# Modulation matvec for the first four pieces: some weight units moved from VectorE to TensorE, with plain loads for the third piece

A Trainium2 kernel in raw Bass, reviewed for correctness before it was run.

## The reference

~~~python
import jax, jax.numpy as jnp
from jax import lax
import numpy as np
D_MODEL = 2048
BATCH = 1
SEQ = 256
DEPTH = 2
MIX = D_MODEL
HALF = MIX // 2
HEAD_DIM = 128
N_HEADS = HALF // HEAD_DIM
POOL_WINDOWS = (2, 4, 8, 16)
POOL_GROUPS = len(POOL_WINDOWS)
POOL_GW = HALF // POOL_GROUPS
MOBA_BLOCK = 256
MOBA_TOPK = 3
MOBA_Q_CHUNK = 64
DSA_TOPK_MAX = 256
DSA_IDX_HEADS = 8
DSA_IDX_DIM = 64
DSA_Q_CHUNK = 128
CONV_WIDTH = 31
N_EVEN = (DEPTH + 1) // 2
N_ODD = DEPTH // 2
EVEN_WIDTHS = (HALF, HALF, HALF, HALF, MIX)
EVEN_IN = 4 * HALF + MIX
ODD_WIDTHS = (HALF, HALF, HALF, DSA_IDX_HEADS * DSA_IDX_DIM, DSA_IDX_HEADS, DSA_IDX_DIM, HALF, HALF, MIX)
ODD_IN = 5 * HALF + DSA_IDX_HEADS * DSA_IDX_DIM + DSA_IDX_HEADS + DSA_IDX_DIM + MIX
EPS = 1e-6
NEG_INF = -1e30
kernel_name = 'hybrid_pool_moba_dsa_conformer_trunk'
def _offsets(widths):
    out, s = [], 0
    for w in widths[:-1]:
        s += w
        out.append(s)
    return out
def _rms(x, g):
    x32 = x.astype(jnp.float32)
    y = x32 * lax.rsqrt(jnp.mean(x32 * x32, axis=-1, keepdims=True) + EPS)
    return (y * g.astype(jnp.float32)).astype(x.dtype)
def _alibi_slopes(n):
    return jnp.exp2(-8.0 * jnp.arange(1, n + 1, dtype=jnp.float32) / n)
def _pool_mixer(u, pool_w, pool_scale):
    S = u.shape[1]
    u32 = u.astype(jnp.float32)
    cs = jnp.cumsum(u32, axis=1)
    t1 = jnp.arange(1, S + 1, dtype=jnp.float32)[None, :, None]
    outs = []
    for g, w in enumerate(POOL_WINDOWS):
        sl = slice(g * POOL_GW, (g + 1) * POOL_GW)
        csg = cs[:, :, sl]
        prev = jnp.pad(csg, ((0, 0), (w, 0), (0, 0)))[:, :S]
        mean = (csg - prev) / jnp.minimum(t1, float(w))
        outs.append(mean - u32[:, :, sl])
    d = jnp.stack(outs, axis=2).astype(u.dtype)
    y = jnp.einsum('bsgc,gcd->bsgd', d, pool_w).reshape(u.shape)
    return y * pool_scale
def _moba_attention(q, k, v):
    B_, S, H, Dh = q.shape
    nb = -(-S // MOBA_BLOCK)
    s_pad = nb * MOBA_BLOCK
    pad = ((0, 0), (0, s_pad - S), (0, 0), (0, 0))
    kb = jnp.pad(k, pad).reshape(B_, nb, MOBA_BLOCK, H, Dh).transpose(0, 3, 1, 2, 4)
    vb = jnp.pad(v, pad).reshape(B_, nb, MOBA_BLOCK, H, Dh).transpose(0, 3, 1, 2, 4)
    kmean = jnp.mean(kb.astype(jnp.float32), axis=3)
    n_sel = max(1, min(MOBA_TOPK, nb - 1))
    slopes = _alibi_slopes(H)[None, :, None, None]
    scale = Dh ** -0.5
    bi = jnp.arange(B_)[:, None, None, None]
    hi = jnp.arange(H)[None, :, None, None]
    blk_ids = jnp.arange(nb)
    in_blk = jnp.arange(MOBA_BLOCK)
    rank = jnp.arange(n_sel)
    def chunk(ci):
        t0 = ci * MOBA_Q_CHUNK
        tq = t0 + jnp.arange(MOBA_Q_CHUNK)
        qc = lax.dynamic_slice_in_dim(q, t0, MOBA_Q_CHUNK, axis=1).transpose(0, 2, 1, 3)
        qc32 = qc.astype(jnp.float32)
        own = t0 // MOBA_BLOCK
        k_own = lax.dynamic_index_in_dim(kb, own, axis=2, keepdims=False)
        v_own = lax.dynamic_index_in_dim(vb, own, axis=2, keepdims=False)
        dist_own = (tq[:, None] - (own * MOBA_BLOCK + in_blk)[None, :]).astype(jnp.float32)
        s_own = jnp.einsum('bhqd,bhkd->bhqk', qc32, k_own.astype(jnp.float32)) * scale - slopes * dist_own
        s_own = jnp.where(dist_own >= 0, s_own, NEG_INF)
        gsc = jnp.einsum('bhqd,bhnd->bhqn', qc32, kmean)
        gsc = jnp.where(blk_ids < own, gsc, NEG_INF)
        _, idx = lax.top_k(gsc, n_sel)
        valid = rank < own
        k_sel = kb[bi, hi, idx]
        v_sel = vb[bi, hi, idx]
        pos_sel = idx[..., None] * MOBA_BLOCK + in_blk
        dist_sel = (tq[None, None, :, None, None] - pos_sel).astype(jnp.float32)
        s_sel = jnp.einsum('bhqd,bhqrkd->bhqrk', qc32, k_sel.astype(jnp.float32)) * scale - slopes[..., None] * dist_sel
        s_sel = jnp.where(valid[:, None], s_sel, NEG_INF).reshape(B_, H, MOBA_Q_CHUNK, n_sel * MOBA_BLOCK)
        p = jax.nn.softmax(jnp.concatenate([s_own, s_sel], axis=-1), axis=-1)
        p_own = p[..., :MOBA_BLOCK]
        p_sel = p[..., MOBA_BLOCK:].reshape(B_, H, MOBA_Q_CHUNK, n_sel, MOBA_BLOCK)
        o = (jnp.einsum('bhqk,bhkd->bhqd', p_own, v_own.astype(jnp.float32))
             + jnp.einsum('bhqrk,bhqrkd->bhqd', p_sel, v_sel.astype(jnp.float32)))
        return o.astype(q.dtype).transpose(0, 2, 1, 3)
    out = lax.map(chunk, jnp.arange(S // MOBA_Q_CHUNK))
    return out.transpose(1, 0, 2, 3, 4).reshape(B_, S, H * Dh)
def _dsa_attention(q, k, v, qi, wi, ki):
    B_, S, H, Dh = q.shape
    n_sel = min(DSA_TOPK_MAX, S // 4)
    slopes = _alibi_slopes(H)[None, :, None, None]
    scale = Dh ** -0.5
    idx_scale = DSA_IDX_DIM ** -0.5
    bi = jnp.arange(B_)[:, None, None]
    pos = jnp.arange(S)
    def chunk(ci):
        t0 = ci * DSA_Q_CHUNK
        tq = t0 + jnp.arange(DSA_Q_CHUNK)
        qic = lax.dynamic_slice_in_dim(qi, t0, DSA_Q_CHUNK, axis=1).astype(jnp.float32)
        wic = lax.dynamic_slice_in_dim(wi, t0, DSA_Q_CHUNK, axis=1).astype(jnp.float32)
        logits = jax.nn.relu(jnp.einsum('bqhd,bsd->bqhs', qic, ki.astype(jnp.float32)) * idx_scale)
        score = jnp.einsum('bqh,bqhs->bqs', wic, logits)
        score = jnp.where(pos[None, None, :] <= tq[None, :, None], score, NEG_INF)
        _, idx = lax.top_k(score, n_sel)
        valid = idx <= tq[None, :, None]
        k_sel = k[bi, idx]
        v_sel = v[bi, idx]
        qc = lax.dynamic_slice_in_dim(q, t0, DSA_Q_CHUNK, axis=1).astype(jnp.float32)
        s = jnp.einsum('bqhd,bqkhd->bhqk', qc, k_sel.astype(jnp.float32)) * scale
        dist = (tq[None, :, None] - idx).astype(jnp.float32)[:, None]
        s = jnp.where(valid[:, None], s - slopes * dist, NEG_INF)
        p = jax.nn.softmax(s, axis=-1)
        o = jnp.einsum('bhqk,bqkhd->bqhd', p, v_sel.astype(jnp.float32))
        return o.astype(q.dtype)
    out = lax.map(chunk, jnp.arange(S // DSA_Q_CHUNK))
    return out.transpose(1, 0, 2, 3, 4).reshape(B_, S, H * Dh)
def _conv_module(a, b, conv_w, conv_b, ln_g, ln_b):
    u = a * jax.nn.sigmoid(b)
    y = lax.conv_general_dilated(u, conv_w[:, None, :].astype(u.dtype), window_strides=(1,),
                                 padding=[(CONV_WIDTH - 1, 0)],
                                 dimension_numbers=('NWC', 'WIO', 'NWC'),
                                 feature_group_count=HALF)
    y32 = (y + conv_b).astype(jnp.float32)
    mu = jnp.mean(y32, axis=-1, keepdims=True)
    var = jnp.mean(jnp.square(y32 - mu), axis=-1, keepdims=True)
    y32 = (y32 - mu) * lax.rsqrt(var + EPS) * ln_g.astype(jnp.float32) + ln_b.astype(jnp.float32)
    return jax.nn.silu(y32).astype(a.dtype)
def setup_inputs(seed: int = 0) -> dict:
    key = jax.random.key(seed)
    ks = jax.random.split(key, 18)
    f32 = jnp.float32
    def nrm(k, shape, s):
        return jax.random.normal(k, shape, f32) * s
    return {
        'x': nrm(ks[0], (BATCH, SEQ, D_MODEL), 1.0),
        'c': nrm(ks[1], (BATCH, D_MODEL), 1.0),
        'norm_g': 1.0 + nrm(ks[2], (DEPTH, D_MODEL), 0.02),
        'ada_w': nrm(ks[3], (DEPTH, D_MODEL, 3 * D_MODEL), 0.5 * D_MODEL ** -0.5),
        'ada_b': nrm(ks[4], (DEPTH, 3 * D_MODEL), 0.02),
        'w_out': nrm(ks[5], (DEPTH, MIX, D_MODEL), MIX ** -0.5),
        'ev_w_in': nrm(ks[6], (N_EVEN, D_MODEL, EVEN_IN), D_MODEL ** -0.5),
        'pool_w': nrm(ks[7], (N_EVEN, POOL_GROUPS, POOL_GW, POOL_GW), POOL_GW ** -0.5),
        'pool_scale': 1.0 + nrm(ks[8], (N_EVEN, HALF), 0.1),
        'moba_qn': 1.0 + nrm(ks[9], (N_EVEN, HEAD_DIM), 0.02),
        'moba_kn': 1.0 + nrm(ks[10], (N_EVEN, HEAD_DIM), 0.02),
        'od_w_in': nrm(ks[11], (N_ODD, D_MODEL, ODD_IN), D_MODEL ** -0.5),
        'dsa_qn': 1.0 + nrm(ks[12], (N_ODD, HEAD_DIM), 0.02),
        'dsa_kn': 1.0 + nrm(ks[13], (N_ODD, HEAD_DIM), 0.02),
        'conv_w': nrm(ks[14], (N_ODD, CONV_WIDTH, HALF), CONV_WIDTH ** -0.5),
        'conv_b': nrm(ks[15], (N_ODD, HALF), 0.02),
        'conv_ln_g': 1.0 + nrm(ks[16], (N_ODD, HALF), 0.02),
        'conv_ln_b': nrm(ks[17], (N_ODD, HALF), 0.02),
    }
def reference(x, c, norm_g, ada_w, ada_b, w_out, ev_w_in, pool_w, pool_scale, moba_qn, moba_kn,
              od_w_in, dsa_qn, dsa_kn, conv_w, conv_b, conv_ln_g, conv_ln_b):
    B_, S, _ = x.shape
    c_act = jax.nn.silu(c)
    for l in range(DEPTH):
        mod = c_act @ ada_w[l] + ada_b[l]
        shift, scl, gate_res = jnp.split(mod[:, None, :], 3, axis=-1)
        h = _rms(x, norm_g[l]) * (1.0 + scl) + shift
        if l % 2 == 0:
            e = l // 2
            z = h @ ev_w_in[e]
            u_a, q, k, v, g = jnp.split(z, _offsets(EVEN_WIDTHS), axis=-1)
            q = _rms(q.reshape(B_, S, N_HEADS, HEAD_DIM), moba_qn[e])
            k = _rms(k.reshape(B_, S, N_HEADS, HEAD_DIM), moba_kn[e])
            v = v.reshape(B_, S, N_HEADS, HEAD_DIM)
            y = jnp.concatenate([_pool_mixer(u_a, pool_w[e], pool_scale[e]),
                                 _moba_attention(q, k, v)], axis=-1)
        else:
            o = l // 2
            z = h @ od_w_in[o]
            q, k, v, qi, wi, ki, ga, gb, g = jnp.split(z, _offsets(ODD_WIDTHS), axis=-1)
            q = _rms(q.reshape(B_, S, N_HEADS, HEAD_DIM), dsa_qn[o])
            k = _rms(k.reshape(B_, S, N_HEADS, HEAD_DIM), dsa_kn[o])
            v = v.reshape(B_, S, N_HEADS, HEAD_DIM)
            qi = qi.reshape(B_, S, DSA_IDX_HEADS, DSA_IDX_DIM)
            wi = wi * (DSA_IDX_HEADS ** -0.5)
            y = jnp.concatenate([_dsa_attention(q, k, v, qi, wi, ki),
                                 _conv_module(ga, gb, conv_w[o], conv_b[o], conv_ln_g[o], conv_ln_b[o])], axis=-1)
        x = x + gate_res * ((y * jax.nn.silu(g)) @ w_out[l])
    return x
_drawn_inputs = setup_inputs
def setup_inputs(seed=0):
    import zlib
    import numpy as np
    out = dict(_drawn_inputs(seed))
    spreads = {}
    factors = {'norm_g': 5.089,
     'ada_b': 2.986,
     'pool_scale': 3.602,
     'moba_qn': 8.0,
     'moba_kn': 8.0,
     'dsa_qn': 8.0,
     'dsa_kn': 8.0,
     'conv_b': 8.0,
     'conv_ln_g': 8.0,
     'conv_ln_b': 8.0}
    for name, (base, spread) in spreads.items():
        noise = np.random.default_rng([zlib.crc32(name.encode()), seed]).standard_normal(out[name].shape)
        drawn = base * np.exp(spread * noise) if base else spread * noise
        out[name] = __import__('jax').numpy.asarray(drawn.astype(out[name].dtype))
    for name, factor in factors.items():
        out[name] = (out[name] * factor).astype(out[name].dtype)
    return out
~~~

## The kernel before

This version passed the check below.

Parts that the change does not touch are left out, as marked.

~~~python
from contextlib import ExitStack
import concourse.bass as bass
from concourse import mybir
F32 = mybir.dt.float32
F32R = mybir.dt.float32r
ALU = mybir.AluOpType
ACT = mybir.ActivationFunctionType
AX_X = mybir.AxisListType.X
P = 128
D_MODEL = 2048
SEQ = 256
HALF = D_MODEL // 2
KC = D_MODEL // P
HC = HALF // P
QT = SEQ // P
EPS = 1e-6
BIG = 2.56e32
NEG_INF = -1e30
DSA_SEL = SEQ // 4
IDX_HEADS = 8
IDX_DIM = 64
CONV_WIDTH = 31
PAD = CONV_WIDTH - 1
KEYS = P + SEQ
U0, Q0, V0, G0, O0 = 0, 8, 24, 32, 48
AB1, QI1, KW1, Q1, V1, G1, O1 = 64, 80, 84, 85, 101, 109, 125
N_SLABS = 141
AHEAD = 2
K0, K1 = Q0 + 8, Q1 + 8
PIECE = 1024
UNITS = D_MODEL // P
GROUP = 4
FIRST = 4 * UNITS
PIECES = [("h", 0, 0), ("h", 0, 1), ("h", 0, 2), ("h", 0, 3), ("h", 1, 0), ("h", 1, 1), ("gate", 0, 0),
          ("gate", 0, 1), ("h", 1, 2), ("h", 1, 3), ("gate", 1, 0), ("gate", 1, 1)]
UNIT_RATES = ((10, 34, 2), (34, 37, 1), (37, 38, 2), (38, 43, 1), (43, 44, 2), (44, 46, 1), (46, 57, 2),
              (57, 58, 1), (58, 61, 2), (61, 62, 1), (62, 70, 1), (70, 72, 2), (110, 111, 2), (112, 113, 2), (115, 117, 1), (121, 125, 1), (125, 132, 2))
H_PIECE = {0: (0, 1, 2, 3), 1: (4, 5, 8, 9)}
GATE = {0: 6, 1: 10}
WIDE = (12, 8)
UNSPLIT = WIDE[0]
RING = 12
TILES = KC
def wide_done(i):
    return 2 * (i + 1) + 4
C_C = 0
C_NORM = C_C + KC
C_ADAB = C_NORM + 2 * KC
C_PSC = C_ADAB + len(PIECES) * HC
C_QK = C_PSC + HC
C_CW = C_QK + 4
C_CB = C_CW + HC * CONV_WIDTH
C_LG = C_CB + HC
C_LB = C_LG + HC
N_PAR = C_LB + HC
def shift_col(layer, j):
    return HC * H_PIECE[layer][j // GROUP] + 4 * (j % GROUP // 2) + 2 + j % 2
def units_at(w):
    first = 4 * UNITS
    for w0, w1, rate in UNIT_RATES:
        if w0 <= w < w1:
            return first + rate * (w - w0), rate
        first += rate * (w1 - w0)
    return None, 0
def conv_plan():
    ops = [(2 * m + s, k) for m in range(HC // 2) for k in range(CONV_WIDTH) for s in range(2)]
    plan, n = {}, 0
    for w0, w1, taps in ((72, 86, 7), (86, 94, 8), (94, 98, 3), (98, 101, 8), (101, 102, 4), (102, 104, 7),
                         (104, 106, 4), (106, 110, 6)):
        for w in range(w0, w1):
            plan[w] = ops[n:n + taps]
            assert all(w > max(AB1 + 2 * j + 1, AB1 + WIDE[1] - 1) for j, _ in plan[w])
            n += taps
    assert n >= len(ops)
    return plan
def build(nc, xT, params, pool_w, w_slabs, ada_units, x1_dram, outT):
    ctx = ExitStack()
    with ctx:
        def sb(name, shape, dt=F32):
            return ctx.enter_context(nc.sbuf_tensor(name, shape, dt))
        def sem(name):
            return ctx.enter_context(nc.semaphore(name))
        raw = sb("raw", [P, 4, 8, P])
        whi = sb("whi", [P, 4, 8, P], F32R)
        wlo = sb("wlo", [P, 4, 8, P], F32R)
        ada = sb("ada", [P, 4, PIECE])
        acc = sb("acc", [P, 2, PIECE])
        hhi = sb("hhi", [P, KC, SEQ], F32R)
        hlo = sb("hlo", [P, KC, SEQ], F32R)
        with ExitStack() as early:
            pre = early.enter_context(nc.sbuf_tensor("pre", [P, RING - 4, PIECE], F32))
        both_g = sb("both_g", [P, KC, 2, SEQ], F32R)
        ghi, glo = both_g[:, :, 0, :], both_g[:, :, 1, :]
        X = sb("X", [P, KC, SEQ])
        V = sb("V", [P, QT, HALF])
        Y = sb("Y", [P, HC, SEQ])
        U = sb("U", [P, HC, PAD + SEQ])
        T = sb("T", [P, 2, SEQ])
        SG = sb("SG", [P, 2, SEQ])
        SP = sb("SP", [P, 2, KEYS])
        PTs = sb("PTs", [P, 2, KEYS])
        KD = sb("KD", [P, QT, P])
        D = sb("D", [P, KEYS])
        MK = sb("MK", [P, KEYS])
        DS = sb("DS", [P, 2, KEYS])
        ident = sb("ident", [P, P])
        ones = sb("ones", [P, P])
        QI = sb("QI", [P, IDX_HEADS // 2, SEQ])
        KW = sb("KW", [P, SEQ])
        KI = sb("KI", [P, SEQ])
        par = sb("par", [P, N_PAR])
        cact = sb("cact", [P, KC])
        tab = sb("tab", [P, 1])
        ctmp = sb("ctmp", [P, KC])
# ... lines 115 to 128 left out
        psum = [ctx.enter_context(nc.psum_tensor(f"bank{i}", [P, 512], F32)) for i in range(8)]
        Z, S, PT, O, M, XB = psum[0:2], psum[2:4], psum[4], psum[5], psum[6], psum[7]
        squares = SP[:, 0, 0:SEQ]
        VX = V[:].rearrange("p a (b t) -> p (a b) t", t=SEQ)
        KT = X[:, HC:2 * HC, :].rearrange("p a t -> p (a t)").rearrange("p (q n) -> p q n", q=QT)
        PW = V[:].rearrange("p a (b c) -> p (a b) c", c=512).rearrange("p g (k n) -> p g k n", k=2)
        poolA, poolB = (t[:].rearrange("p a b -> p (a b)")[:, 0:2 * (SEQ + 16)].rearrange("p (c t) -> p c t", c=2)
                        for t in (SP, PTs))
        par_in, pw_in = sem("par_in"), sem("pw_in")
        x_in = [sem(f"x_in{i}") for i in range(2)]
        raw_in = [sem(f"raw_in{i}") for i in range(4)]
        wide_in = [sem(f"wide_in{i}") for i in range(4)]
        ada_in = [sem(f"ada_in{i}") for i in range(RING)]
        hi_done = sem("hi_done")
        lo_done = sem("lo_done")
        pe_half = sem("pe_half")
        z_free = [sem(f"z_free{i}") for i in range(2)]
        ada_done = sem("ada_done")
        acc_zero = sem("acc_zero")
        mod_sum = sem("mod_sum")
        half_sum = sem("half_sum")
        mod_done = sem("mod_done")
        cexp = sem("cexp")
        const = sem("const")
        pool_self = sem("pool_self")
        dve_seq = sem("dve_seq")
        act_seq = sem("act_seq")
        sq_done = sem("sq_done")
        stat_done = sem("stat_done")
        var_ready = sem("var_ready")
        root_done = sem("root_done")
        diag_ready = sem("diag_ready")
        spread = sem("spread")
        rr_ready = sem("rr_ready")
        r_copied = sem("r_copied")
        q_read = sem("q_read")
        s_read = sem("s_read")
        xr_done = sem("xr_done")
        h_done = sem("h_done")
        hhi_done = sem("hhi_done")
# ... lines 169 to 190 left out
        N_TAPS = HC * CONV_WIDTH
# ... lines 192 to 198 left out
        def now(w, t):
            return w if t is None else w + 2 * t
        def unit_slot(n):
            return n % RING if n < FIRST else n % 4
        def unit_uses(n, t):
            uses = n // RING + 1 if n < FIRST else -(-FIRST // RING) + (n - FIRST) // 4 + 1
            return uses if t is None else uses + t
        def unit_at(n):
            slot = unit_slot(n)
            return ada[:, slot, :] if slot < 4 else pre[:, slot - 4, :]
# ... lines 209 to 213 left out
        def x_written(eng, layer, count):
            last = (O0, O1)[layer] + count - 1
            for w in (last - 1, last):
                eng.wait_ge(z_free[w % 2], w // 2 + 2)
        def wide(s):
# ... lines 219 to 227 left out
        def load_wide(eng, i):
            if i >= 4:
                eng.wait_ge(pe_half, wide_done(i - 4))
            eng.dma_start(wide_tiles(i), w_slabs[i:i + 1].rearrange("a p k n -> p (a k) n"))\
               .then_inc(wide_in[i % 4], 16)
        def sums(p, j):
            return M if p < 2 and j >= HC // 2 else O
        def load_slab(eng, w, t):
            for half in range(2):
                slot = half_slot(w, half)
                if w >= UNSPLIT + 2:
                    eng.wait_ge(lo_done, 2 * now(w, t) + half + 1)
                elif not half:
                    eng.wait_ge(pe_half, wide_done(w - 4))
                k0 = K0 if w < V0 else K1
                if k0 <= w < k0 + HC:
                    second = (w - k0) % 2
                    k = 8 * second + 4 * half
                    eng.dma_start(raw[:, slot].rearrange("p (a k) n -> p a (k n)", a=2),
                                  w_slabs[bass.ds(now(w - second, t), 2), :, k:k + 4, :]
                                  .rearrange("a p k n -> p a (k n)")).then_inc(raw_in[slot], 16)
                    continue
                eng.dma_start(raw[:, slot], w_slabs[bass.ds(now(w, t), 1), :, 8 * half:8 * half + 8, :]
                              .rearrange("a p k n -> p (a k) n")).then_inc(raw_in[slot], 16)
        @block.sync
        def _(sp):
            sp.sem_inc(lo_done, 4 + 2 * UNSPLIT)
            sp.sem_inc(ada_done, 4)
            sp.dma_start(par[:], params).then_inc(par_in, 16)
            def load_units(n, count, t):
                for u in range(count):
                    unit = n + u if t is None else n + u + 4 * t
                    if n >= FIRST:
                        sp.wait_ge(ada_done, unit + 1)
                    elif unit >= RING:
                        sp.wait_ge(ada_done, unit - RING + 5)
                    sp.dma_start(unit_at(n + u), ada_units[bass.ds(unit, 1)].rearrange("a p n -> p (a n)"))\
                      .then_inc(ada_in[unit_slot(n + u)], 16)
            def load_halves(p, first, last):
                for n in range(first, last):
                    unit, half, u = UNITS * p + n, n // 8, n % 8
                    sp.wait_ge(ada_done, unit - RING + 5)
                    sp.dma_start(unit_at(unit).rearrange("p (a n) -> p a n", a=2),
                                 ada_units[UNITS * p + 2 * u:UNITS * p + 2 * u + 2, :,
                                           PIECE // 2 * half:PIECE // 2 * (half + 1)]
                                 .rearrange("a p n -> p a n")).then_inc(ada_in[unit_slot(unit)], 16)
            load_units(0, 4, None)
            for part in range(2):
                sp.dma_start(X[:, HC * part:HC * (part + 1), :], xT[:, HC * part:HC * (part + 1), :])\
                  .then_inc(x_in[part], 16)
            load_units(4, UNITS - 4, None)
            load_wide(sp, 0)
            load_units(UNITS, 3, None)
            load_wide(sp, 1)
            load_units(UNITS + 3, 4, None)
            load_wide(sp, 2)
            load_units(UNITS + 7, 9, None)
            load_wide(sp, 3)
            for i, first, last in ((4, 0, 3), (5, 3, 8), (6, 8, 11), (7, 11, 13), (8, 13, 16)):
                load_halves(2, first, last)
                load_wide(sp, i)
            for i, first, last in ((9, 0, 8), (10, 8, 12), (11, 12, 16)):
                load_units(3 * UNITS + first, last - first, None)
                load_wide(sp, i)
            def step(w, t):
                load_slab(sp, w + AHEAD, t)
                load_units(*units_at(w), t)
            for w0, w1 in ((10, 14), (14, 22), (22, 34), (34, 48), (48, 62), (62, 72),
                           (72, 91), (91, 99), (99, 110), (110, 125), (125, 131),
                           (131, 132), (132, N_SLABS - AHEAD)):
                if w0 in (10, 34, 48, 62, 110, 131):
                    for w in range(w0, w1):
                        step(w, None)
                else:
                    run(sp, w0, w1, step)
            for j in range(KC - 4, KC):
                w = O1 + j
                sp.wait_ge(z_free[w % 2], w // 2 + 2)
                sp.dma_start(outT[:, j:j + 1, :], X[:, j:j + 1, :]).then_inc(last_store, 16)
            sp.wait_ge(last_store, 4 * 16)
        @block.gpsimd
        def _(pool):
            n = [0]
            def own(ins):
                n[0] += 1
                ins.then_inc(pool_self, 1)
                pool.wait_ge(pool_self, n[0])
            pool.memset(acc[:, 0, :], 0.0).then_inc(acc_zero, 1)
            pool.memset(acc[:, 1, :], 0.0).then_inc(acc_zero, 1)
            pool.memset(tab[:], 1.0).then_inc(const, 1)
            pool.memset(ones[:], 1.0).then_inc(const, 1)
            own(pool.memset(ident[:], 0.0))
            pool.affine_select(out=ident[:], in_=ident[:], compare_op=ALU.not_equal, fill=1.0, base=0,
                               pattern=[[-1, P]], channel_multiplier=1).then_inc(const, 1)
            pool.memset(U[:, :, 0:PAD], 0.0).then_inc(const, 1)
            pool.iota(rc[:], pattern=[[1, 16]], base=1, channel_multiplier=0,
                      allow_small_or_imprecise_dtypes=True).then_inc(const, 1)
            for c0, c1, q0 in ((0, P, 0), (P, KEYS, P)):
                own(pool.iota(D[:, c0:c1], pattern=[[1, c1 - c0]], base=-q0, channel_multiplier=-1,
                              allow_small_or_imprecise_dtypes=True))
                own(pool.affine_select(out=D[:, c0:c1], in_=D[:, c0:c1], compare_op=ALU.is_ge, fill=-BIG,
                                       base=q0, pattern=[[-1, c1 - c0]], channel_multiplier=1))
            def clear(piece):
                pool.wait_ge(mod_sum, piece - 1)
                pool.memset(acc[:, piece % 2, :], 0.0).then_inc(acc_zero, 1)
            def q_stats(w):
                squared = T[:, w % 2, :]
# ... lines 335 to 418 left out
        def _(act):
# ... lines 420 to 442 left out
            def full_h(chunks):
                for j in chunks:
                    col = shift_col(0, j)
                    act.wait_ge(xr_done, j + 1)
                    act.activation(X[:, j, :], X[:, j, :], ACT.Identity, bias=mod[:, col:col + 1])\
                       .then_inc(h_done, 1)
                    act.wait_ge(h_done, j + 1)
                    act.activation(hhi[:, j, :], X[:, j, :], ACT.Copy).then_inc(hhi_done, 1)
            def upper_h(layer, chunks):
                for j in chunks:
                    col = shift_col(layer, j)
                    act.wait_ge(xr_done, KC * layer + j + 1)
                    act.activation(hhi[:, j, :], X[:, j, :], ACT.Identity, bias=mod[:, col:col + 1])\
                        .then_inc(hhi_done, 1)
# ... lines 457 to 721 left out
        def _(pe):
            for b in range(2):
                pe.sem_inc(z_free[b], 1)
            mm = nc.tensor.matmul
            def keep_warm(count, out=PT[:, 0:P]):
                for _ in range(count):
                    mm(out, ones[:], ident[:], start=True, stop=True)
            def slab(w, t, ahi, alo, gated_last=None, between=None):
                out = Z[w % 2][:, 0:SEQ]
                pe.wait_ge(z_free[w % 2], bank_uses(w, t) + 1)
                for half in range(2):
                    s = half_slot(w, half)
                    pe.wait_ge(lo_done, 2 * now(w, t) + half + 1 + 4)
                    for k in range(8):
# ... lines 736 to 741 left out
                        if between is not None and c < KC - 1:
                            between(c)
                    last.then_inc(pe_half, 1)
            def slab_both(w, t, gated_last=None, between=None):
                out = Z[w % 2]
                pe.wait_ge(z_free[w % 2], bank_uses(w, t) + 1)
                for half in range(2):
                    s = half_slot(w, half)
                    pe.wait_ge(lo_done, 2 * now(w, t) + half + 1 + 4)
                    for k in range(8):
                        c = 8 * half + k
                        if gated_last is not None and c >= KC - 2:
                            pe.wait_ge(glo_done, gated_last - KC + c + 1)
                        if c:
                            mm(out[:, 0:SEQ], wlo[:, s, k, :], ghi[:, c, :], start=False, stop=False,
                               skip_group_check=True)
                        last = mm(out[:], whi[:, s, k, :], flat(both_g[:, c]), start=(c == 0), stop=(c == KC - 1),
                                  skip_group_check=True)
                        if c == 0:
                            mm(out[:, 0:SEQ], wlo[:, s, k, :], ghi[:, c, :], start=False, stop=False,
                               skip_group_check=True)
                        if between is not None and c < KC - 1:
                            between(c)
                    last.then_inc(pe_half, 1)
            def wide_chunk(layer, w0, c):
                count = WIDE[layer]
                pe.wait_ge(hhi_done, KC * layer + c + 1)
                for s in range(count):
                    half, k = (count * c + s) // 8, (count * c + s) % 8
                    slot = half_slot(w0, half)
                    if s == 0 or k == 0:
                        pe.wait_ge(lo_done, 2 * w0 + half + 1 + 4)
                    mm(wide(s), whi[:, slot, k, :], hhi[:, c, :], start=(c == 0 and s % 2 == 0), stop=False,
                       skip_group_check=True)
                    mm(wide(s), wlo[:, slot, k, :], hhi[:, c, :], start=False, stop=False, skip_group_check=True)
                pe.wait_ge(hlo_done, KC * layer + c + 1)
                for s in range(count):
                    half, k = (count * c + s) // 8, (count * c + s) % 8
                    last = mm(wide(s), whi[:, half_slot(w0, half), k, :], hlo[:, c, :], start=False,
                              stop=(c == KC - 1), skip_group_check=True)
                    if k == 7:
                        last.then_inc(pe_half, 1)
            def unsplit_chunk(c):
                pe.wait_ge(h_done, c + 1)
                for s in range(WIDE[0]):
                    i, k = (WIDE[0] * c + s) // TILES, (WIDE[0] * c + s) % TILES
                    if s == 0 or k == 0:
                        pe.wait_ge(wide_in[i % 4], 16 * (i // 4 + 1))
                    last = mm(wide(s), wide_tiles(i)[:, k, :], X[:, c, :], start=(c == 0 and s % 2 == 0),
                              stop=(c == KC - 1), skip_group_check=True)
                    if k % 8 == 7:
                        last.then_inc(pe_half, 1)
            def slab_h(w, t):
                slab(w, t, hhi, hlo)
            def slab_g(w, t):
                slab(w, t, ghi, glo)
            def by_token(bank, chunk, first, last):
                for q in range(QT):
                    ins = mm(bank[:, q:q + 1], chunk[:, q * P:(q + 1) * P], ones[:, 0:1],
                             start=(first and q == 0), stop=last, skip_group_check=True)
                return ins
            def x_stat(i, runtime=None):
                pe.wait_ge(sq_done, (i if runtime is None else runtime) + 1)
                by_token(M, T[:, i % 2, :], i % KC == 0, i % KC == KC - 1).then_inc(stat_done, 1)
            def spread_token(i):
                pe.wait_ge(diag_ready, i + 1)
                for q in range(QT):
                    ins = mm(XB[:, q * P:(q + 1) * P], ones[:], KD[:, q, :], start=True, stop=True)
                ins.then_inc(spread, 1)
            def reduce_part(p, j, half=False):
                if j == 0 and not half:
                    pe.wait_ge(ada_done, UNITS * (p + 1) + 4)
                    if p >= 1:
                        pe.wait_ge(mod_done, p)
                    if p >= 6:
                        pe.wait_ge(o_copied, HC if p < 10 else 2 * HC)
                ins = mm(sums(p, j)[:, j:j + 1], acc[:, p % 2, j * P:(j + 1) * P], ones[:, 0:1], start=True, stop=True)
                if j == HC - 1:
                    ins.then_inc(mod_sum, 1)
                return ins
            def reduce_piece(p):
                for j in range(HC):
                    reduce_part(p, j)
            def with_piece(p):
                return lambda c: c < HC and reduce_part(p, c)
            def qk_stats(w, t, q0):
                pe.wait_ge(z_free[w % 2], bank_uses(w, t) + 2)
# ... lines 829 to 832 left out
            def pool_product(g):
# ... lines 834 to 842 left out
                ins.then_inc(pool_mm, 1)
            def slab_v(w, v0, keys=False):
                pair, second = (w - v0) // 2, (w - v0) % 2
                b = (v0 + pair) % 2
# ... lines 847 to 849 left out
                for half in range(2):
                    s = half_slot(w, half)
                    pe.wait_ge(lo_done, 2 * w + half + 1 + 4)
                    for k in range(4):
# ... lines 854 to 858 left out
                        for q in range(QT):
# ... lines 860 to 865 left out
                            last = mm(out, hhi[:, c, tokens], lower, start=False, stop=(c == KC - 1),
                                      skip_group_check=True)
                    last.then_inc(pe_half, 1)
            def attend(layer, v0, w):
                i = w - v0 - 3
# ... lines 871 to 890 left out
                if 0 <= i - 1 < HC:
# ... lines 892 to 897 left out
                    for keys in range(0, KEYS, P):
                        ins = nc.tensor.transpose(PT[:, keys:keys + P], SP[:, a % 2, keys:keys + P], ident[:])
                    ins.then_inc(pt_done, 1)
                if 0 <= i - 2 < HC:
# ... lines 902 to 904 left out
                    pe.wait_ge(z_free[b], (v0 + 1 - b) // 2 + 1 + 2 * (h // 4 + 1))
                    pe.wait_ge(mod_done, 6 if layer == 0 else 10)
                    if a:
                        pe.wait_ge(o_copied, a)
                    mm(O[:, 0:SEQ], V[:, 0, h * P:(h + 1) * P], PTs[:, a % 2, 0:SEQ], start=True, stop=False)
                    mm(O[:, P:SEQ], V[:, 1, h * P:(h + 1) * P], PTs[:, a % 2, SEQ:KEYS],
                       start=False, stop=True).then_inc(pv_done, 1)
            def logits(hh):
                c, p0 = hh // 2, IDX_DIM * (hh % 2)
# ... lines 914 to 918 left out
                    pe.wait_ge(ki_in, 16)
                if hh >= 2:
                    pe.wait_ge(relu, hh - 1)
                mm(S[hh % 2][:, 0:P], QI[p0:p0 + IDX_DIM, c, 0:P], keys[p0:p0 + IDX_DIM, 0:P],
                   start=True, stop=True)
                mm(S[hh % 2][:, P:KEYS], QI[p0:p0 + IDX_DIM, c, P:SEQ], keys[p0:p0 + IDX_DIM, :],
                   start=True, stop=True).then_inc(logit, 1)
            pe.wait_ge(const, 3)
            for i in range(KC):
                x_stat(i)
            spread_token(0)
            def warm_until(units, last):
                for u in range(units, last + 1):
                    pe.wait_ge(ada_done, u + 4)
                    keep_warm(4, O[:, SEQ:SEQ + P])
            halved = (2, 3)
            def reduce_half(p, half):
                pe.wait_ge(ada_done, UNITS * p + 8 * (half + 1) + 4 if p in halved else UNITS * (p + 1) + 4)
                if not half and p:
                    pe.wait_ge(mod_done, p)
                for j in range(4 * half, 4 * half + 4):
                    ins = reduce_part(p, j, half=True)
                if not half:
                    ins.then_inc(half_sum, 1)
            for c in range(12):
                p = c // GROUP
                if c % GROUP == 0 and p not in halved:
                    if p:
                        warm_until(UNITS + 13, UNITS + 15)
                    else:
                        warm_until(11, 15)
                    reduce_half(p, 0)
                    reduce_half(p, 1)
                if c % GROUP == GROUP - 1 and p + 1 in halved:
                    reduce_half(p + 1, 0)
                if c % GROUP == 1 and p in halved:
                    reduce_half(p, 1)
                unsplit_chunk(c)
            unsplit_chunk(12)
            unsplit_chunk(13)
            pe.wait_ge(ada_done, UNITS * 4 + 4)
            for j in range(4, HC):
                reduce_part(3, j)
            keep_warm(6, M[:, 0:P])
            unsplit_chunk(14)
            unsplit_chunk(15)
            def slab_stat(q0):
                def step(w, t):
                    slab_h(w, t)
                    qk_stats(w - 1, t, q0)
                return step
            slab_h(12, None)
            for i in range(4):
                pe.wait_ge(q_read, i + 1)
                for q in range(QT):
                    ins = mm(M[:, q * KC + i:q * KC + i + 1], (T, SG)[i // 2][:, i % 2, q * P:(q + 1) * P],
                             ones[:, 0:1], start=True, stop=True)
                ins.then_inc(qk_stat, 1)
            slab_h(13, None)
# ... lines 978 to 981 left out
            for w in range(K0, V0):
                slab_v(w, K0, keys=True)
                if w == K0:
                    qk_stats(w - 1, None, Q0)
# ... lines 986 to 999 left out
            run(pe, 37, 42, slab_h)
            slab(42, None, hhi, hlo, between=with_piece(6))
            run(pe, 43, O0, slab_h)
            pe.wait_ge(glo_done, KC - 2)
# ... lines 1004 to 1055 left out
            run(pe, 117, 124, slab_h)
            slab(124, None, hhi, hlo, between=with_piece(10))
            pe.wait_ge(glo_done, 2 * KC - 2)
            slab_both(125, None, 2 * KC)
            run(pe, 126, 133, slab_both)
            slab_both(133, None, between=with_piece(11))
            run(pe, 134, N_SLABS, slab_both)
        @block.vector
        def _(dve):
# ... lines 1065 to 1070 left out
            def lo(w, t, halves=(0, 1)):
                for half in halves:
                    s = half_slot(w, half)
                    dve.wait_ge(hi_done, 2 * now(w, t) + half + 1)
                    dve.tensor_tensor(wlo[:, s], raw[:, s], whi[:, s].bitcast(F32), ALU.subtract)\
                        .then_inc(lo_done, 1)
            def add_units(first, count, t):
                for u in range(count):
                    unit = first + u if t is None else first + u + 4 * t
                    p = first // UNITS
                    k = unit - UNITS * p
                    dve.wait_ge(ada_in[unit_slot(first + u)], 16 * unit_uses(first + u, t))
                    dve.wait_ge(ada_done, unit + 4)
                    dve.scalar_tensor_tensor(acc[:, p % 2, :], unit_at(first + u), cact[:, bass.ds(k, 1)],
                                             acc[:, p % 2, :], ALU.mult, ALU.add).then_inc(ada_done, 1)
            def units(w, t):
                first, count = units_at(w)
                if count:
                    if t is None and first % UNITS == 0:
                        dve.wait_ge(acc_zero, first // UNITS + 1)
                    add_units(first, count, t)
            def half_units(first, count):
                for unit in range(first, first + count):
                    u, p, half = unit % UNITS, unit // UNITS, PIECE // 2
                    out = acc[:, p % 2, PIECE // 2 * (u // 8):PIECE // 2 * (u // 8 + 1)]
                    k = 2 * (u % 8)
                    dve.wait_ge(ada_in[unit_slot(unit)], 16 * unit_uses(unit, None))
                    dve.wait_ge(ada_done, unit + 4)
                    seq(dve.scalar_tensor_tensor(out, unit_at(unit)[:, 0:half], cact[:, k:k + 1], out,
                                                 ALU.mult, ALU.add))
                    settle()
                    dve.scalar_tensor_tensor(out, unit_at(unit)[:, half:], cact[:, k + 1:k + 2], out,
                                             ALU.mult, ALU.add).then_inc(ada_done, 1)
            def keep_cols(p, c0, c1):
                return dve.tensor_tensor(mod[:, p * HC + c0:p * HC + c1], sums(p, c0)[:, c0:c1],
                                         par[:, C_ADAB + p * HC + c0:C_ADAB + p * HC + c1], ALU.add)
            def keep_piece(p, first=0):
                dve.wait_ge(mod_sum, p + 1)
                keep_cols(p, first, HC).then_inc(mod_done, 1)
            def gain_cols(layer, g, h0, h1):
                p, j = H_PIECE[layer][g], GROUP * g + 2 * h0
                col = C_NORM + KC * layer + j
                scales = mod[:, p * HC + 4 * h0:p * HC + 4 * h1].rearrange("p (h c) -> p h c", c=4)[:, :, 0:2]
# ... lines 1114 to 1116 left out
            def make_gain(layer, g, h0=0):
                dve.wait_ge(mod_done, H_PIECE[layer][g] + 1)
                gain_cols(layer, g, h0, 2).then_inc(gain_ready, 1)
            def rsqrt(i, cols, src, count, keys=None):
                a, s, r, y = (st[:, k, 0:cols] for k in (0, 1, 2, 3))
                if keys is not None:
                    parts = a.rearrange("p (q n) -> p q n", q=QT)
                    seq(dve.tensor_scalar(parts[:, :, HC:KC], keys, 1.0 / count, EPS, ALU.mult, ALU.add))
# ... lines 1125 to 1141 left out
            def norm_x(layer, j):
                if layer or j % GROUP >= 2:
                    dve.wait_ge(gain_ready, 4 * layer + j // GROUP + 1)
                if layer and j % 4 == 0:
                    dve.wait_ge(store[j // 4], 16)
                factors = (DS[:, 0, 0:SEQ], XB[:, 0:SEQ])[layer]
                dve.scalar_tensor_tensor(X[:, j, :], X[:, j, :], hgain[:, j:j + 1], factors,
                                         ALU.mult, ALU.mult).then_inc(xr_done, 1)
            def lower_h(layer, j):
                col = shift_col(layer, j)
                dve.wait_ge(xr_done, KC * layer + j + 1)
                dve.wait_ge(hhi_done, KC * layer + j + 1)
                if layer == 0:
# ... lines 1155 to 1264 left out
            def conv(w):
                for j, k in plan.get(w, ()):
                    wcol = C_CW + j * CONV_WIDTH + k
                    if k == 0:
                        dve.wait_ge(u_done, max(4, j + 1))
                        ins = dve.tensor_scalar(Y[:, j, :], U[:, j, 0:SEQ], par[:, wcol:wcol + 1],
                                                par[:, C_CB + j:C_CB + j + 1], ALU.mult, ALU.add)
# ... lines 1272 to 1281 left out
            settle()
            seq(dve.tensor_tensor(cact[:], ctmp[:], par[:, C_C:C_C + KC], ALU.mult))
            dve.wait_ge(const, 5)
            seq(dve.reciprocal(rc[:], rc[:]))
            settle()
            def first_half(p):
                dve.wait_ge(half_sum, p + 1)
                seq(keep_cols(p, 0, 4))
                settle()
                seq(gain_cols(0, p, 0, 1))
                settle()
                norm_x(0, GROUP * p)
                norm_x(0, GROUP * p + 1)
            def second_half(p):
                keep_piece(p, first=4)
                make_gain(0, p, h0=1)
                norm_x(0, GROUP * p + 2)
                norm_x(0, GROUP * p + 3)
            dve.wait_ge(acc_zero, 1)
            add_units(0, 11, None)
            dve.wait_ge(stat_done, KC)
            rsqrt(0, QT, M[:, 0:QT], D_MODEL)
            token_diag()
            add_units(11, 5, None)
            dve.wait_ge(r_copied, 1)
            first_half(0)
            second_half(0)
            dve.wait_ge(acc_zero, 2)
            add_units(UNITS, 16, None)
            dve.wait_ge(acc_zero, 3)
            first_half(1)
            second_half(1)
            half_units(2 * UNITS, 8)
            half_units(2 * UNITS + 8, 1)
            first_half(2)
            half_units(2 * UNITS + 9, 7)
            dve.wait_ge(acc_zero, 4)
            half_units(48, 1)
            second_half(2)
            half_units(49, 7)
            half_units(56, 1)
            for j in range(6):
                lower_h(0, j)
            first_half(3)
            half_units(57, 7)
            second_half(3)
            for j in range(6, 14):
                lower_h(0, j)
            lower_h(0, 14)
            lower_h(0, 15)
            def plain(w, t):
                lo(w + AHEAD, t, (0,))
                units(w, t)
                lo(w + AHEAD, t, (1,))
            plain(10, None)
            plain(11, None)
            plain(12, None)
            dve.wait_ge(z_free[0], WIDE[0] // 2 + 1)
            pool_branch(0)
            plain(13, None)
            dve.wait_ge(z_free[1], WIDE[0] // 2 + 1)
            pool_branch(1)
            run(dve, 14, 16, plain)
            plain(16, None)
            dve.wait_ge(s_read, 4)
# ... lines 1347 to 1400 left out
            split_gated(O0 - 1, None, G0, 0)
            dve.wait_ge(mod_done, GATE[0] + 1)
            dve.wait_ge(xr_in[0], 16)
            step_o(O0, 0)(48, None)
# ... lines 1405 to 1409 left out
            for w in range(52, 56):
                step_o(O0, 0)(w, None)
            dve.wait_ge(mod_done, GATE[0] + 2)
            dve.wait_ge(xr_in[2], 16)
            step_o(O0, 0)(56, None)
# ... lines 1415 to 1536 left out
            for half in range(2):
# ... lines 1538 to 1541 left out
                if half:
                    lo(w0 + AHEAD, None)
                    keep_piece(11)
                dve.wait_ge(mod_done, GATE[1] + half + 1)
                if half:
                    add_x(w0, None, O1, 1)
# ... lines 1548 to 1554 left out
def kernel(**inputs):
# ... lines 1556 to 1575 left out
    def by_token(v):
        return v.reshape(HC // 2, 2, P, KC, P).transpose(0, 2, 3, 1, 4).reshape(HC // 2, P, 2, KC, P)\
            .transpose(0, 2, 1, 3, 4).reshape(HC, P, KC, P)
    def wide(first):
        return first.transpose(2, 0, 1, 3).reshape(len(first), KC, P, P).transpose(0, 2, 1, 3)
    w_slabs = np.concatenate([wide(w_slabs[:WIDE[0]]), w_slabs[WIDE[0]:V0], by_token(w_slabs[V0:G0]), w_slabs[G0:AB1],
# ... lines 1582 to 1610 left out
    args = [nc.dram_tensor(name, a.shape, F32, kind="ExternalInput").ap() for name, a in arrays.items()]
    args.append(nc.dram_tensor("x1_dram", (P, KC, SEQ), F32, kind="Internal").ap())
    args.append(nc.dram_tensor("outT", (P, KC, SEQ), F32, kind="ExternalOutput").ap())
# ... lines 1614 to 1618 left out
~~~

## The change

VectorE forms `acc += unit * cact` for every modulation weight unit, and TensorE then sums `acc` over the partitions. The change gives units 31, 47, 55 and 63 to TensorE, which multiplies the unit directly by a `cact` column into the PSUM columns where the partition sum of `acc` is later accumulated. The third piece returns to whole-row units, so its rearranging DMA is dropped. The `reduce_half` reductions and the new products are placed inside the wide-slab chunks so that TensorE fills its waits, and `ada_done` is topped up from TensorE so that later counts stay as they were.

~~~diff
--- before.py
+++ after.py
@@ -39,9 +39,12 @@
 GATE = {0: 6, 1: 10}
 WIDE = (12, 8)
 UNSPLIT = WIDE[0]
 RING = 12
+ON_PE = (31, 47, 55, 63)
 TILES = KC
+def added(unit):
+    return unit - sum(3 * UNITS <= u < unit < FIRST for u in ON_PE)
 def wide_done(i):
     return 2 * (i + 1) + 4
 C_C = 0
 C_NORM = C_C + KC
@@ -146,8 +149,9 @@
         ada_done = sem("ada_done")
         acc_zero = sem("acc_zero")
         mod_sum = sem("mod_sum")
         half_sum = sem("half_sum")
+        pe_added = sem("pe_added")
         mod_done = sem("mod_done")
         cexp = sem("cexp")
         const = sem("const")
         pool_self = sem("pool_self")
@@ -253,25 +257,23 @@
         def _(sp):
             sp.sem_inc(lo_done, 4 + 2 * UNSPLIT)
             sp.sem_inc(ada_done, 4)
             sp.dma_start(par[:], params).then_inc(par_in, 16)
+            def slot_free(unit):
+                last = unit - RING
+                if last in ON_PE:
+                    sp.wait_ge(pe_added, ON_PE.index(last) + 1)
+                elif last >= 0:
+                    sp.wait_ge(ada_done, added(last) + 5)
             def load_units(n, count, t):
                 for u in range(count):
                     unit = n + u if t is None else n + u + 4 * t
                     if n >= FIRST:
                         sp.wait_ge(ada_done, unit + 1)
-                    elif unit >= RING:
-                        sp.wait_ge(ada_done, unit - RING + 5)
+                    else:
+                        slot_free(unit)
                     sp.dma_start(unit_at(n + u), ada_units[bass.ds(unit, 1)].rearrange("a p n -> p (a n)"))\
                       .then_inc(ada_in[unit_slot(n + u)], 16)
-            def load_halves(p, first, last):
-                for n in range(first, last):
-                    unit, half, u = UNITS * p + n, n // 8, n % 8
-                    sp.wait_ge(ada_done, unit - RING + 5)
-                    sp.dma_start(unit_at(unit).rearrange("p (a n) -> p a n", a=2),
-                                 ada_units[UNITS * p + 2 * u:UNITS * p + 2 * u + 2, :,
-                                           PIECE // 2 * half:PIECE // 2 * (half + 1)]
-                                 .rearrange("a p n -> p a n")).then_inc(ada_in[unit_slot(unit)], 16)
             load_units(0, 4, None)
             for part in range(2):
                 sp.dma_start(X[:, HC * part:HC * (part + 1), :], xT[:, HC * part:HC * (part + 1), :])\
                   .then_inc(x_in[part], 16)
@@ -283,9 +285,9 @@
             load_wide(sp, 2)
             load_units(UNITS + 7, 9, None)
             load_wide(sp, 3)
             for i, first, last in ((4, 0, 3), (5, 3, 8), (6, 8, 11), (7, 11, 13), (8, 13, 16)):
-                load_halves(2, first, last)
+                load_units(2 * UNITS + first, last - first, None)
                 load_wide(sp, i)
             for i, first, last in ((9, 0, 8), (10, 8, 12), (11, 12, 16)):
                 load_units(3 * UNITS + first, last - first, None)
                 load_wide(sp, i)
@@ -780,11 +782,13 @@
                     last = mm(wide(s), whi[:, half_slot(w0, half), k, :], hlo[:, c, :], start=False,
                               stop=(c == KC - 1), skip_group_check=True)
                     if k == 7:
                         last.then_inc(pe_half, 1)
-            def unsplit_chunk(c):
+            def unsplit_chunk(c, at=None, between=None):
                 pe.wait_ge(h_done, c + 1)
                 for s in range(WIDE[0]):
+                    if s == at:
+                        between()
                     i, k = (WIDE[0] * c + s) // TILES, (WIDE[0] * c + s) % TILES
                     if s == 0 or k == 0:
                         pe.wait_ge(wide_in[i % 4], 16 * (i // 4 + 1))
                     last = mm(wide(s), wide_tiles(i)[:, k, :], X[:, c, :], start=(c == 0 and s % 2 == 0),
@@ -930,37 +934,90 @@
             def warm_until(units, last):
                 for u in range(units, last + 1):
                     pe.wait_ge(ada_done, u + 4)
                     keep_warm(4, O[:, SEQ:SEQ + P])
-            halved = (2, 3)
+            def add_unit(unit):
+                p, n = unit // UNITS, unit % UNITS
+                pe.wait_ge(ada_in[unit_slot(unit)], 16 * unit_uses(unit, None))
+                if p < 3:
+                    for j in range(HC):
+                        ins = mm(sums(p, j)[:, j:j + 1], unit_at(unit)[:, j * P:(j + 1) * P], cact[:, n:n + 1],
+                                 start=j == 0 or p < 2 and j == HC // 2, stop=False, skip_group_check=True)
+                else:
+                    half, k = n // 8, 2 * (n % 8)
+                    for i in range(HC):
+                        j = 4 * half + i % 4
+                        ins = mm(sums(p, j)[:, j:j + 1], unit_at(unit)[:, i * P:(i + 1) * P],
+                                 cact[:, k + i // 4:k + i // 4 + 1], start=i == 0, stop=False, skip_group_check=True)
+                ins.then_inc(pe_added, 1)
+            def reduce_column(p, j):
+                return mm(sums(p, j)[:, j:j + 1], acc[:, p % 2, j * P:(j + 1) * P], ones[:, 0:1],
+                          start=p == 0 and j % (HC // 2) == 0, stop=True,
+                          skip_group_check=True)
+            def reduce_whole(p):
+                pe.wait_ge(ada_done, UNITS * (p + 1) - p + 4)
+                for j in range(HC // 2):
+                    ins = reduce_column(p, j)
+                    if p and j == 0:
+                        ins.then_inc(ada_done, 1)
+                ins.then_inc(half_sum, 1)
+                for _ in range(3):
+                    mm(M[:, SEQ:SEQ + P], ones[:], ident[:], start=False, stop=True, skip_group_check=True)
+                for j in range(HC // 2, HC):
+                    ins = reduce_column(p, j)
+                ins.then_inc(mod_sum, 1)
+                pe.wait_ge(xr_done, GROUP * p + 1)
+                keep_warm(3, O[:, SEQ:SEQ + P])
+            def reduce_third():
+                pe.wait_ge(ada_done, 3 * UNITS - 1 + 4)
+                for j in range(HC):
+                    ins = reduce_column(2, j)
+                    if j == 0:
+                        ins.then_inc(ada_done, 1)
+                    if j == HC // 2 - 1:
+                        ins.then_inc(half_sum, 1)
+                ins.then_inc(mod_sum, 1)
+                keep_warm(4, M[:, SEQ:SEQ + P])
+            def unit_47():
+                pe.wait_ge(mod_done, 2)
+                add_unit(47)
             def reduce_half(p, half):
-                pe.wait_ge(ada_done, UNITS * p + 8 * (half + 1) + 4 if p in halved else UNITS * (p + 1) + 4)
-                if not half and p:
+                last = max(u for u in range(UNITS * p + 8 * half, UNITS * p + 8 * half + 8) if u not in ON_PE)
+                pe.wait_ge(ada_done, added(last) + 5)
+                if not half:
                     pe.wait_ge(mod_done, p)
                 for j in range(4 * half, 4 * half + 4):
-                    ins = reduce_part(p, j, half=True)
-                if not half:
-                    ins.then_inc(half_sum, 1)
-            for c in range(12):
-                p = c // GROUP
-                if c % GROUP == 0 and p not in halved:
-                    if p:
-                        warm_until(UNITS + 13, UNITS + 15)
-                    else:
-                        warm_until(11, 15)
-                    reduce_half(p, 0)
-                    reduce_half(p, 1)
-                if c % GROUP == GROUP - 1 and p + 1 in halved:
-                    reduce_half(p + 1, 0)
-                if c % GROUP == 1 and p in halved:
-                    reduce_half(p, 1)
-                unsplit_chunk(c)
-            unsplit_chunk(12)
-            unsplit_chunk(13)
-            pe.wait_ge(ada_done, UNITS * 4 + 4)
-            for j in range(4, HC):
-                reduce_part(3, j)
-            keep_warm(6, M[:, 0:P])
+                    ins = reduce_column(p, j)
+                    if p == 3 and j == 4:
+                        ins.then_inc(ada_done, 2)
+                ins.then_inc(mod_sum if half else half_sum, 1)
+            def unit_55():
+                pe.wait_ge(mod_done, 3)
+                add_unit(55)
+            def unit_63():
+                pe.wait_ge(xr_done, 3 * GROUP + 1)
+                add_unit(63)
+            def unit_31():
+                pe.wait_ge(mod_done, 1)
+                add_unit(31)
+            warm_until(11, 15)
+            reduce_whole(0)
+            unsplit_chunk(0)
+            unsplit_chunk(1)
+            unsplit_chunk(2)
+            unsplit_chunk(3, 10, unit_31)
+            reduce_whole(1)
+            unsplit_chunk(4)
+            unsplit_chunk(5)
+            unsplit_chunk(6)
+            unsplit_chunk(7, 9, unit_47)
+            reduce_third()
+            unsplit_chunk(8)
+            unsplit_chunk(9)
+            unsplit_chunk(10, 9, unit_55)
+            unsplit_chunk(11, 7, lambda: reduce_half(3, 0))
+            unsplit_chunk(12, 9, unit_63)
+            unsplit_chunk(13, 9, lambda: reduce_half(3, 1))
             unsplit_chunk(14)
             unsplit_chunk(15)
             def slab_stat(q0):
                 def step(w, t):
@@ -1090,13 +1147,15 @@
                         dve.wait_ge(acc_zero, first // UNITS + 1)
                     add_units(first, count, t)
             def half_units(first, count):
                 for unit in range(first, first + count):
+                    if unit in ON_PE:
+                        continue
                     u, p, half = unit % UNITS, unit // UNITS, PIECE // 2
                     out = acc[:, p % 2, PIECE // 2 * (u // 8):PIECE // 2 * (u // 8 + 1)]
                     k = 2 * (u % 8)
                     dve.wait_ge(ada_in[unit_slot(unit)], 16 * unit_uses(unit, None))
-                    dve.wait_ge(ada_done, unit + 4)
+                    dve.wait_ge(ada_done, added(unit) + 4)
                     seq(dve.scalar_tensor_tensor(out, unit_at(unit)[:, 0:half], cact[:, k:k + 1], out,
                                                  ALU.mult, ALU.add))
                     settle()
                     dve.scalar_tensor_tensor(out, unit_at(unit)[:, half:], cact[:, k + 1:k + 2], out,
@@ -1306,30 +1365,25 @@
             dve.wait_ge(r_copied, 1)
             first_half(0)
             second_half(0)
             dve.wait_ge(acc_zero, 2)
-            add_units(UNITS, 16, None)
+            add_units(UNITS, 15, None)
             dve.wait_ge(acc_zero, 3)
             first_half(1)
             second_half(1)
-            half_units(2 * UNITS, 8)
-            half_units(2 * UNITS + 8, 1)
-            first_half(2)
-            half_units(2 * UNITS + 9, 7)
+            add_units(2 * UNITS, 15, None)
             dve.wait_ge(acc_zero, 4)
             half_units(48, 1)
+            dve.wait_ge(mod_sum, 3)
+            first_half(2)
             second_half(2)
             half_units(49, 7)
             half_units(56, 1)
-            for j in range(6):
-                lower_h(0, j)
             first_half(3)
             half_units(57, 7)
             second_half(3)
-            for j in range(6, 14):
+            for j in range(KC):
                 lower_h(0, j)
-            lower_h(0, 14)
-            lower_h(0, 15)
             def plain(w, t):
                 lo(w + AHEAD, t, (0,))
                 units(w, t)
                 lo(w + AHEAD, t, (1,))
~~~

## The check

The check is the build for the chip, then a run in the instruction-level simulator with its race detector on. The run must end, and the outputs must be finite and agree with the reference within bounds. The ways it can end:

A. it passes
B. a data race: two accesses to the same memory (SBUF, PSUM or DRAM) that nothing orders, a PSUM bank conflict among them
C. a semaphore race: a wait that different increments can meet, or an increment or clear that is not ordered with a wait and can change what the wait sees
D. deadlock or hang: instructions wait on each other for ever, whether the build finds the cycle, the simulator stops, or the run times out
E. NaN or inf turns up in an output or on the way
F. wrong values: finite, but they differ from the reference by more than the check allows
G. a read of memory that was never written or still holds another tile's data, or an access out of bounds
H. the build refuses the kernel: no space, an operand or instruction that the hardware rules do not allow, or a check of the builder such as low-precision accumulation
I. the chip stops the program with an error

## The review, before the run

**`ada_done` counts.** SP seeds 4.
- VectorE's unit 30 brings the count to 35. `reduce_whole(1)` waits for 32-1+4 = 35 and its first column adds 1. Unit 32 waits for 36.
- Unit 46 gives 51. `reduce_third` waits for 51 and adds 1. Unit 48 waits for `added(48) + 4` = 52.
- Unit 54 gives 59, which `reduce_half(3, 0)` and unit 56 (55+4) both wait for.
- Unit 62 gives 66. `reduce_half(3, 1)` waits for 66 and adds 2. Unit 64 waits for 68, the old number.

Each TensorE increment follows a wait on VectorE's last one, and VectorE waits before its next. The two incrementing engines are therefore totally ordered.

**Ring slots.**
- Unit 43 overwrites unit 31 (slot 7) after `pe_added` 1, and unit 59 overwrites unit 47 after `pe_added` 2.
- Unit 44 waits for 37, which is unit 32 done. Unit 60 waits for 53, which is unit 48 done.
- Unit 67 reuses slot 3 of unit 63 and waits for 68. That value comes only from a matmul issued after `add_unit(63)`.
- Units 64 to 66 wait for 65 to 67, which is late enough for units 60 to 62.
- `ada_in` targets for the TensorE units are 3, 4, 5 and 6 uses of slots 7, 11, 7 and 3, and these match `unit_uses`.
- `both_g` appears to reuse `pre`. Its writes come from gated slabs, long after unit 55 is read.

**PSUM written bits.**
- `add_unit(31)` starts O at j=0 and M at j=4, and `reduce_column` then adds with `start=False`.
- The three warm matmuls in M between the halves use `start=False` at columns 256 to 383. They leave the bits of columns 4 to 7 alone and land on bits that an earlier start cleared.
- `keep_warm` into O (`start=True`) runs only before piece 0's sum is opened or after the piece's O columns are finished.
- Unit 47 to `reduce_third`, 55 to `reduce_half(3, 0)` and 63 to `reduce_half(3, 1)` have only `wide(s)` matmuls between them. Those already had to avoid O and M in the passing version.
- Unit 63's start clears bits of columns 0 to 3, which are already reduced and read.

**Bank conflicts.**
- VectorE reads O for pieces 0 and 1 while TensorE writes M. TensorE returns to O after `xr_done` `GROUP * p + 1`, which follows that read and its `settle()`.
- M is written again only after `mod_done` 1 or 2.
- For piece 2 both halves lie in O. The new `dve.wait_ge(mod_sum, 3)` holds the first read until all eight columns are written.
- `unit_55` waits for `mod_done` 3, and `unit_63` waits for `xr_done` 13.

**Deadlock.**
- Unit 47 is needed inside chunk 7. Its load needs wide 3 consumed (chunk 5), `pe_added` 1 and VectorE's unit 35.
- Unit 55 needs wide 4 consumed (chunk 6) and unit 43.
- Unit 56, which precedes `first_half(3)`, needs wide 5 consumed (end of chunk 7).
- Unit 63 needs wide 6 consumed (chunk 9) and unit 51.
- Of piece 3's two halves, the `h_done` waits of chunks 12 and 13 need only `first_half(3)`. Its sum is produced in chunk 11, and the second half in chunk 13 feeds chunk 14. No cycle appears.
- Moving every `lower_h` to the end delays only `hlo`, whose visible TensorE readers run after chunk 15.

**Layout and values.**
- Piece 3 was loaded plainly before and consumed by `half_units`, so the host stores it in halves. `add_unit` indexes `cact[:, k + i // 4]` and `j = 4 * half + i % 4` the same way.
- Piece 2 was stored plainly and is now read plainly.
- `cact` is ordered before TensorE by `ada_done`. All operands are fp32.

**Least trusted place.** `ins.then_inc(ada_done, 2)` is the only visible compute instruction that increments by more than 1. The Trainium skill's overview page speaks of compute semaphores stepping by 1, so a builder objection is possible. After that come the hidden Pool and ACT lines, which might depend on the earlier `lower_h` order.

A 80%, B 4%, C 3%, D 4%, E 1%, F 3%, G 1%, H 3%, I 1%.

Forecast: A

## The result

The version passed the check. It also gave the right result on a Trainium2 chip.

## Which parts matter

Each of these was run through the same check:

- the change without its part at lines 257 to 273 (from `def load_units(n, count, t):`) of the kernel before: passed the check
- the change without its part at lines 934 to 1094 (from `halved = (2, 3)`) of the kernel before: deadlocked ("DeadlockException: Deadlock detected! / simulate(): machine quiescent with 28 timeline(s) still parked — deadlock: /   core 0 I-1075: parked on SemWait { wait: SyncWait { sync_type: semaphore, id: 131, ant_name: Some("mod_sum"), wait_mode: sem_ge_imm, wait_value: Some(2), wait_reg: None }, receive_overhead_ns: 35 }")
- the change without its part at lines 1098 to 1310 (from `dve.wait_ge(ada_done, unit + 4)`) of the kernel before: failed with a data race ("RaceCondition: Single-core race (core 0) / READ(acc) without proper synchronization with prior op WRITE(acc) which is DVE instruction #51, but this READ is only synchronized with DVE instructions through #50. / Prior Instruction I-8709 : DVE TensorScalarPtr wait:S[ada_done]>=35 out=[dt.float32@acc_set+1024:[[2048, 128], [1, 1024]]] in=[dt.float32@pre_set+3072:[[8192, 128], [1, 1024]], dt.float32@cact_set+15:[[16, 128], [1, 1]], dt.float32@acc_set+1024:[[2048, 128], [1, 1024]]] op0=AluOpType.mult reverse0=False op1=AluOpType.add reverse1=False apply_trans")

## Why

The change moves work between engines, so it holds only if three sets of numbers move together: the units that VectorE skips, the `ada_done` values that TensorE waits for, and the increments that TensorE adds back.

**Counts.** SP seeds `ada_done` with 4.
- Units 0 to 30 bring it to 35, which is what `reduce_whole(1)` waits for (`UNITS * (p + 1) - p + 4`). Its first column adds 1.
- Units 32 to 46 give 51, `reduce_third` waits for 51, and its first column makes 52.
- Units 48 to 54 give 59, which both `reduce_half(3, 0)` and unit 56 wait for. `added` drops by one from unit 56 on.
- Units 56 to 62 give 66. `reduce_half(3, 1)` adds 2, and unit 64 finds its old number, 68.

Two runs with parts left out confirm that the sides are tied.

**TensorE part left out: deadlock.** VectorE's `add_units(UNITS, 15, None)` stops the count at 35, and after its wait for `acc_zero` 3 `first_half(1)` waits for `half_sum` 2. TensorE's old `reduce_half(1, 0)` waits for 36 before it issues the matmul that raises `half_sum`. VectorE's next increment lies behind `first_half(1)`, so neither moves. The message names only a waiter on `mod_sum` at 2. Pool's `clear(3)` fits that, but its call is not shown, so the cycle is a deduction.

**VectorE counts left out: data race.** Here VectorE adds all 16 units of piece 1. The named write waits for `ada_done` 35, reads `pre_set+3072` (slot 7) and `cact_set+15`, and writes the second half of `acc`. That is unit 31. The reader is ordered only through the VectorE instruction before it, which fits `reduce_whole(1)` at 35; the printed text does not name the reader.

**Ring slots.** The run without the new `slot_free` still passed, and numbers explain it. It differs from the old rule only for units 43 and 59. The old waits there are 36 and 52, exactly the values that TensorE's later matmuls produce after `add_unit(31)` and `add_unit(47)`. `pe_added` therefore permits an earlier load and is not needed for safety here.

**Written bits.** `add_unit` opens the sum with `start=True`, and `reduce_column` uses `start=False` for every piece but the first. The three warm matmuls inside `reduce_whole` go to M with `start=False`. By the Trainium skill's page "PSUM — Partial Sum Buffer", a starting matmul clears the bits of the whole bank in the quadrants it writes. `keep_warm` into M at that spot would have made the next `reduce_column` overwrite unit 31's share of columns 4 to 7, giving finite wrong values (not run).

**Bank conflicts.**
- For pieces 0 and 1, VectorE reads O after `half_sum` while TensorE is in M. TensorE returns to O only after `pe.wait_ge(xr_done, GROUP * p + 1)`, which follows that read.
- Piece 2 lies wholly in O and TensorE writes on after `half_sum`, so `dve.wait_ge(mod_sum, 3)` holds the read back. Without it, VectorE's read of O could overlap TensorE's writes (not run).
- The warm matmuls of `reduce_third` go to M, away from VectorE's reads.
- `unit_31`, `unit_47`, `unit_55` and `unit_63` each wait for the read before the columns or bank are written again.

**Layout.** Piece 3 is stored in halves. `add_unit` uses `j = 4 * half + i % 4` and `cact` column `k + i // 4`, as `half_units` does.

**Not settled.** No run shown isolates the written bits, the `mod_sum` wait, the moved `lower_h` calls or the increment by 2. The left-out Pool and ACT lines are covered only by the runs that passed and the chip result.

## On a chip

The result states that this version also gave the right result on a Trainium2 chip, so correctness there is not left to the simulator alone. Speed is not shown, and nothing shown says how many chip runs were made. By the Trainium skill's PSUM page, accumulation mistakes give wrong numbers without an error, and bank collisions arise when two engines' accesses overlap in time, so the order rests on the waits in the code.

## The review in hindsight

The forecast was right. The step that decided it was the numeric walk through `ada_done`: 35, 51, 59, 66 and then 68, with each TensorE increment placed between two of VectorE's. The two failing runs break that agreement, one from each side.

The written-bits step was also sound. It saw that the warm matmuls in M use `start=False` and so leave columns 4 to 7 alone.

One step stopped short. "Unit 43 overwrites unit 31 (slot 7) after `pe_added` 1, and unit 59 overwrites unit 47 after `pe_added` 2" is true. It did not compare the old waits, 36 and 52, which the run without `slot_free` shows to be enough. Both values come from TensorE matmuls issued after the matmuls that read the units, so the review's own counts contained the answer.

The place given least trust, `ins.then_inc(ada_done, 2)`, drew no objection from the builder. The agreement between `add_units(UNITS, 15, None)` and the wait in `reduce_whole` would have been the better choice, since leaving out either side fails.

## What to carry to other kernels

When work that raises a shared counter moves to another engine, write out the counter's value after each step and compare it with every wait on both sides: here one side alone deadlocked and the other alone raced. Check also whether an older wait already covers a reused buffer through a later instruction that completes after the reader, as TensorE's matmuls do in program order, since a new semaphore may then only allow an earlier start. When a sum is opened by one matmul and finished by later ones, check that no starting matmul touches that bank and quadrant in between, because such a matmul clears the bits of the whole bank there.
